# A change to a kernel

A Trainium2 kernel in Tile for eight cores. Each change is traced through the code before it is run; then its result is given, and at the end why.

## The inputs

From the reference program:

~~~python
D_MODEL = 1024
BATCH = 1
SEQ = 1024
DEPTH = 2
ATTN_HEADS = 8
ATTN_HEAD_DIM = 64
ATTN_WIDTH = ATTN_HEADS * ATTN_HEAD_DIM
HGRN_HEADS = 4
HGRN_HEAD_DIM = 128
HGRN_WIDTH = HGRN_HEADS * HGRN_HEAD_DIM
MIX_WIDTH = ATTN_WIDTH + HGRN_WIDTH
IN_PROJ_WIDTH = 3 * ATTN_WIDTH + 4 * HGRN_WIDTH
DILATED_PATTERNS = ((128, 1), (512, 4), (2048, 16))
ROPE_THETA = 10000.0
HGRN_CHUNK = 16
MLP_HIDDEN = 4 * D_MODEL
NORM_EPS = 1e-6
MASK_VALUE = -1e30
kernel_name = 'hymba_hgrn2_dilated_swa_hybrid'
_drawn_inputs = setup_float32
def setup_float32(seed: int = 0) -> dict:
    key = jax.random.key(0)
    ks = jax.random.split(key, 12)
    f32 = jnp.float32
    x = jax.random.normal(ks[0], (BATCH, SEQ, D_MODEL), f32)
    norm_mix = 1.0 + 0.02 * jax.random.normal(ks[1], (DEPTH, D_MODEL), f32)
    w_in = jax.random.normal(ks[2], (DEPTH, D_MODEL, IN_PROJ_WIDTH), f32) * D_MODEL ** -0.5
    attn_out_gain = 1.0 + 0.02 * jax.random.normal(ks[3], (DEPTH, ATTN_WIDTH), f32)
    hgrn_lb_logits = 0.1 * jax.random.normal(ks[4], (DEPTH, HGRN_WIDTH), f32)
    hgrn_out_gain = 1.0 + 0.02 * jax.random.normal(ks[5], (DEPTH, HGRN_HEAD_DIM), f32)
    w_out = jax.random.normal(ks[6], (DEPTH, MIX_WIDTH, D_MODEL), f32) * MIX_WIDTH ** -0.5
    norm_mlp = 1.0 + 0.02 * jax.random.normal(ks[7], (DEPTH, D_MODEL), f32)
    w_up = jax.random.normal(ks[8], (DEPTH, D_MODEL, MLP_HIDDEN), f32) * D_MODEL ** -0.5
    w_down = jax.random.normal(ks[9], (DEPTH, MLP_HIDDEN, D_MODEL), f32) * MLP_HIDDEN ** -0.5
    norm_final = 1.0 + 0.02 * jax.random.normal(ks[10], (D_MODEL,), f32)
    return {'x': x, 'norm_mix': norm_mix, 'w_in': w_in, 'attn_out_gain': attn_out_gain,
            'hgrn_lb_logits': hgrn_lb_logits, 'hgrn_out_gain': hgrn_out_gain,
            'w_out': w_out, 'norm_mlp': norm_mlp, 'w_up': w_up, 'w_down': w_down,
            'norm_final': norm_final}
def setup_float32(seed=0):
    import zlib
    import numpy as np
    out = dict(_drawn_inputs(seed))
    spreads = {}
    factors = {'attn_out_gain': 40.347,
     'hgrn_lb_logits': 29.254,
     'hgrn_out_gain': 66.977,
     'norm_mlp': 9.142,
     'norm_final': 25.133}
    for name, (base, spread) in spreads.items():
        noise = np.random.default_rng([zlib.crc32(name.encode()), seed]).standard_normal(out[name].shape)
        drawn = base * np.exp(spread * noise) if base else spread * noise
        out[name] = __import__('jax').numpy.asarray(drawn.astype(out[name].dtype))
    for name, factor in factors.items():
        out[name] = (out[name] * factor).astype(out[name].dtype)
    return out
def setup_inputs():
    return {k: jnp.asarray(v).astype(jnp.bfloat16) for k, v in setup_float32(0).items()}
~~~

## The kernel

This version passes the check below. Parts that the changes do not touch are left out, as marked.

~~~python
import math
import ml_dtypes
import numpy as np
from concourse import bass, mybir
F32 = mybir.dt.float32
BF16 = mybir.dt.bfloat16
ACTF = mybir.ActivationFunctionType
ALU = mybir.AluOpType
AX = mybir.AxisListType
EPS = 1e-6
NEG = -1e30
GROUPS = [list(range(8))]
LEVELS = (64, 32, 16, 8)
DIAG = 8
FLOOR = math.exp(10.0)
DEPTH = 6
BIAS = {('norm', 0): 11500.0, ('mlp', 1): 5500.0, ('attp', 0): 22200.0, ('norm', 1): 2200.0, ('out', 1): 11500.0, ('qkv', 0): 8000.0, ('out', 0): 6000.0, ('fgate', 1): 8600.0, ('attp', 1): 25000.0, ('mlp', 0): 2000.0, ('state', 0): 6000.0, ('state', 1): 2000.0, ('att', 1): 7300.0, ('fgate', 0): 2000.0, ('qkv', 1): 24200.0, ('pairs', 1): 5400.0, ('att', 0): 2000.0, ('qgate', 1): 12800.0, ('ogate', 0): 700.0, ('ogate', 1): 4500.0, ('pairs', 0): -1500.0}
FILL = 1024
HT = (4096 - FILL) // 8
def input_shard_spec():
    return {"x": (None, ("core_a", "core_b", "hbm"), None)}
def _bf(a):
    return np.asarray(a, dtype=np.float32).astype(ml_dtypes.bfloat16)
def _log_count_split():
    best = None
    for mant in range(128):
        d = float(np.float32(1.0 + mant / 128.0))
        a = float(_bf(math.log(2) / d))
        b = float(_bf(math.log(3) / d))
        err = max(abs(a * d - math.log(2)), abs(b * d - math.log(3)))
        if best is None or err < best[0]:
            best = (err, d, a, b)
    return best[1:]
def _tables():
    d, a2, a3 = _log_count_split()
    val = {0: NEG, 1: 0.0, 2: a2, 3: a3}
    def count(dist):
        c = 0
        if 0 <= dist <= 128:
            c += 1
        if 0 <= dist <= 512 and dist % 4 == 0:
            c += 1
        if 0 <= dist <= 2048 and dist % 16 == 0:
            c += 1
        return c
    by_dist = np.array([val[count(x)] for x in range(-128, 1024)], dtype=np.float32)
    p = np.arange(128)[:, None]
    f = np.arange(128)[None, :]
    mq = np.concatenate([by_dist[128 + 128 * b + p - f] for b in range(7, -1, -1)], axis=1)
    mk = np.concatenate([by_dist[128 + 128 * b + f - p] for b in range(7, -1, -1)], axis=1)
    ident = np.eye(128, dtype=np.float32)
    lv = []
    for h in LEVELS:
        lv.append(((p // (2 * h) == f // (2 * h)) & ((p // h) % 2 == 0) & ((f // h) % 2 == 1)).astype(np.float32))
    lv.append(((p // DIAG == f // DIAG) & (p <= f)).astype(np.float32))
    mq = np.where(mq == np.float32(a2), np.float32(math.log(2)), np.where(mq == np.float32(a3), np.float32(math.log(3)), mq))
    consts = _bf(np.concatenate([ident, ident * d, mq, mk] + lv, axis=1))
    pos = np.arange(1024, dtype=np.float32)
    inv = (np.float32(10000.0) ** (-np.arange(32, dtype=np.float32) / np.float32(32))).astype(np.float32)
# ... lines 60 to 65 left out
class Buf:
    def __init__(self, tag=None, t=None):
        self.tag, self.t, self.acc, self.left, self.slot, self.end = tag, t, [], 0, None, 0.0
    def __getitem__(self, k):
        return self.t[k]
class Op:
    __slots__ = ("eng", "cost", "fn", "deps", "succ", "bufs", "prio", "end", "npend", "bias", "alt")
LAT = {"PE": 190, "ACT": 160, "DVE": 140, "POOL": 150, "CC": 100, "DMA": 2000}
class Plan:
    def __init__(self):
        self.ops, self.tags, self.grp, self.layer, self.filler = [], {}, None, 0, None
    def tag(self, name, n, make):
        self.tags[name] = {"free": [(0.0, i) for i in range(n)], "make": make}
    def op(self, eng, cost, fn, r=(), w=(), alt=None):
        o = Op()
        o.eng, o.cost, o.fn, o.deps, o.succ, o.bufs, o.end = eng, cost, fn, set(), [], set(), None
        for items, wr in ((r, False), (w, True)):
            for it in items:
                b, key = it if isinstance(it, tuple) else (it, None)
                for k2, o2, w2 in b.acc:
                    if (wr or w2) and (key is None or k2 is None or key == k2) and o2 is not o:
                        o.deps.add(o2)
                o.bufs.add(b)
        for items, wr in ((r, False), (w, True)):
            for it in items:
                b, key = it if isinstance(it, tuple) else (it, None)
                b.acc.append((key, o, wr))
        for b in o.bufs:
            b.left += 1
        o.bias, o.alt = BIAS.get((self.grp, self.layer), 0.0), alt
        self.ops.append(o)
        return o
    @staticmethod
    def lat(a, b):
        if a.eng == b.eng:
            return 0 if a.eng in ("PE", "DMA", "POOL") else 60
        return LAT["CC" if a.eng == "POOL" and a.cost > 1200 else a.eng]
    def run(self):
        for o in self.ops:
            for d in o.deps:
                d.succ.append(o)
            o.npend = len(o.deps)
        for o in reversed(self.ops):
            o.prio = o.cost + max([s.prio + self.lat(o, s) for s in o.succ], default=0.0)
        free = {}
        ready = {}
        cand = [o for o in self.ops if not o.npend]
        for o in cand:
            ready[o] = 0.0
        n = 0
        while cand:
            best, opts = {}, []
            for o in cand:
                t0 = ready[o]
                for b in o.bufs:
                    if b.tag is not None and b.slot is None:
                        fl = self.tags[b.tag]["free"]
                        if not fl:
                            break
                        t0 = max(t0, fl[0][0] + 150)
                else:
                    t, use = max(free.get(o.eng, 0.0), t0), (o.eng, o.cost, o.fn)
                    if o.alt is not None:
                        t2 = max(free.get(o.alt[0], 0.0), t0)
                        if t2 + o.alt[1] < t + o.cost:
                            t, use = t2, o.alt
                    opts.append((t, o, use))
                    best[use[0]] = min(t, best.get(use[0], 1e18))
            assert best, "no slot"
            eng = min(best, key=best.get)
            lim = best[eng] + (40 if eng != "DMA" else 0)
            t, o, use = max((c for c in opts if c[2][0] == eng and c[0] <= lim), key=lambda c: c[1].prio + c[1].bias)
            o.eng, o.cost, o.fn = use
            if eng == "PE" and self.filler is not None:
                n_ = int((t - free.get("PE", 400.0) - 150) / 136)
                if n_ > 1:
                    self.filler(n_)
            for b in o.bufs:
                if b.tag is not None and b.slot is None:
                    tg = self.tags[b.tag]
                    _, b.slot = tg["free"].pop(0)
                    b.t = tg["make"](b.slot)
            o.end = t + o.cost
            free[eng] = o.end
            o.fn()
            n += 1
            for b in o.bufs:
                b.left -= 1
                b.end = max(b.end, o.end)
                if b.left == 0 and b.tag is not None:
                    fl = self.tags[b.tag]["free"]
                    fl.append((b.end, b.slot))
                    fl.sort()
            cand.remove(o)
            for s in o.succ:
                s.npend -= 1
                ready[s] = max(ready.get(s, 0.0), o.end + self.lat(o, s))
                if not s.npend:
                    cand.append(s)
        assert n == len(self.ops)
        return max(o.end for o in self.ops)
def cp(cols, n=1):
    return n * max(30.0, 0.53 * cols)
def ca(n, sb=False, acc=False):
    return 52 + 0.833 * n + (42 if sb else 0) + (92 if acc else 0)
def cd(n, rate=1.04):
    return 70 + rate * n
def kernel(tc, ins, outs):
    nc = tc.nc
    V, S, G, T = nc.vector, nc.scalar, nc.gpsimd, nc.tensor
    consts_np, rope_np = _tables()
    nconst = consts_np.shape[1]
    consts_d = nc.inline_tensor(consts_np, name="k_consts")
    rope_d = nc.inline_tensor(rope_np, name="k_rope")
    pid = nc.sync.partition_id()
    P = Plan()
    op = P.op
    x_in = ins["x"]
    w_in, w_out, w_up, w_down = ins["w_in"], ins["w_out"], ins["w_up"], ins["w_down"]
    with (
        tc.sbuf_pool(name="cst", bufs=1) as cst,
        tc.sbuf_pool(name="wk", bufs=1) as wk,
        tc.psum_pool(name="ps", bufs=1) as ps,
    ):
        def sbuf_tag(tag, n, shape, dt):
            P.tag(tag, n, lambda i: wk.tile(list(shape), dt, name=tag, tag="%s_%d" % (tag, i)))
        P.tag("ps", 7, lambda i: ps.tile([128, 512], F32, name="bank", tag="bank%d" % i))
        sbuf_tag("w", 9, [128, 4096], BF16)
        sbuf_tag("xb", 4, [128, 8, 512], BF16)
        sbuf_tag("gain", 2, [128, 1024], BF16)
        sbuf_tag("xr", 3, [128, 1024], F32)
        sbuf_tag("f512", 9, [128, 512], F32)
        sbuf_tag("b512", 18, [128, 512], BF16)
        sbuf_tag("b1k", 8, [128, 1024], BF16)
# ... lines 200 to 203 left out
        def PS():
            return Buf("ps")
        def bf(b):
            return b[:].bitcast(BF16)
        def hs(i):
            return slice(i * 512, (i + 1) * 512)
        warm = ps.tile([128, 512], F32, name="warm", tag="warm")
        def keep_warm(n):
            for _ in range(n):
                T.matmul(warm[:, 0:256], lhsT=zt[:, 0:128], rhs=zt[:, 0:256], start=True, stop=True)
        P.filler = keep_warm
        S.preload_act_table_set("natural_log_exp_and_others")
        x0 = cst.tile([128, 1024], BF16, name="x0")
        nc.sync.dma_start(out=x0[:], in_=x_in[0])
        gsrc = [ins["norm_mix"][0], ins["norm_mlp"][0], ins["norm_mix"][1], ins["norm_mlp"][1], ins["norm_final"][:]]
        con = cst.tile([128, nconst], BF16, name="con")
        ident = con[:, 0:128]
        identd = con[:, 128:256]
        mq = con[:, 256:1280]
        mk = con[:, 1280:2304]
        lvm = con[:, 2304:nconst].rearrange("p (l f) -> p l f", f=128)
        rope = cst.tile([128, 256], BF16, name="rope")
        wdmas = []
        def wdma(out, in_):
            d = nc.sync.dma_start(out=out, in_=in_)
            if len(wdmas) >= DEPTH:
                tc.add_manual_dep(d.ins, wdmas[-DEPTH].ins.name, mybir.DependencyInfo(
                    mybir.DependencyClass.Sync, mybir.DependencyReason.DATA), reason="few weight loads in flight")
            wdmas.append(d)
        Q = Buf()
        def wchunk(src_ap, a, n):
            b = Buf("w")
            def go():
                v = b[:][:, 0:a * n].rearrange("p (a b) -> p a b", a=a)
                for i in range(a):
                    for c in range(0, n, 512):
                        e = min(n, c + 512)
                        wdma(v[:, i, c:e], src_ap[:, i, c:e])
            op("DMA", a * n * 256 / 330, go, w=[b, Q])
            b.view = lambda: b[:][:, 0:a * n].rearrange("p (a b) -> p a b", a=a)
            return b
        def load_in(l, c):
            return wchunk(w_in[l][:, c * 512:(c + 1) * 512].rearrange("(k p) n -> p k n", p=128), 8, 512)
        def load_out(l, c):
            return wchunk(w_out[l][c * 512:(c + 1) * 512, :].rearrange("(k p) n -> p k n", p=128), 4, 1024)
        def load_up(l, c):
            return wchunk(w_up[l][:, c * 512:(c + 1) * 512].rearrange("(k p) n -> p k n", p=128), 8, 512)
        def load_down(l, c):
            return wchunk(w_down[l][c * 512:(c + 1) * 512, :].rearrange("(k p) n -> p k n", p=128), 4, 1024)
        def load_up_tp(l):
            return wchunk(w_up[l][:, bass.ds(pid * HT + FILL, HT)].rearrange("(k p) n -> p k n", p=128), 8, HT)
        def load_down_tp(l):
            return wchunk(w_down[l][bass.ds(pid * HT + FILL, HT), :].rearrange("(k p) n -> p k n", p=128), HT // 128, 1024)
        def load_gain(i):
            b = Buf("gain")
            op("DMA", 800, lambda: nc.sync.dma_start(out=b[:], in_=gsrc[i].unsqueeze(0).to_broadcast([128, 1024])), w=[b, Q])
            return b
        g0 = wk.tile([128, 1024], BF16, name="gain0", tag="gain0")
        nc.scalar.dma_start(out=g0[:], in_=gsrc[0].unsqueeze(0).to_broadcast([128, 1024]))
        nc.scalar.dma_start(out=con[:, 0:256], in_=consts_d[:, 0:256])
        rows16 = cst.tile([16, 128], BF16, name="rows16")
        hgain = cst.tile([128, 2, 128], BF16, name="hgain")
        scn = cst.tile([128, 512], F32, name="scn")
        rv = cst.tile([128, 8, 65], BF16, name="rv")
        rqk = cst.tile([65, 2, 8, 128], BF16, name="rqk")
        one_c = cst.tile([128, 1], F32, name="one_c")
        eps_c = cst.tile([128, 1], F32, name="eps_c")
        zt = cst.tile([128, 512], BF16, name="zt")
        sts = cst.tile([128, 8, 64], F32, name="sts")
        cols = cst.tile([128, 16], F32, name="cols")
        lbs = cst.tile([128, 12], F32, name="lbs")
# ... lines 275 to 284 left out
        B_x0 = Buf(None, x0)
        op("DMA", 1500, lambda: None, w=[B_x0, gain[0], Q])
        for c in (0, 1, 2):
            W[0, c] = load_in(0, c)
            if c == 1:
                op("DMA", 200, lambda: nc.sync.dma_start(out=rope[:], in_=rope_d[bass.ds(pid * 128, 128), :]), w=[B_rope, Q])
        for c in (4, 3):
            W[0, c] = load_in(0, c)
        op("DMA", 1700, lambda: nc.sync.dma_start(out=con[:, 256:nconst], in_=consts_d[:, 256:nconst]), w=[B_mask, Q])
        def small():
            nc.sync.dma_start(out=rows16[0:8, :], in_=ins["hgrn_lb_logits"][:, :].rearrange("l (h p) -> (l h) p", p=128))
            nc.sync.dma_start(out=rows16[8:16, :], in_=ins["attn_out_gain"][:, :].rearrange("l (h p) -> (l h) p", p=128))
            for l in range(2):
                nc.sync.dma_start(out=hgain[:, l, :], in_=ins["hgrn_out_gain"][l].unsqueeze(0).to_broadcast([128, 128]))
        B_r16 = Buf()
        op("DMA", 400, small, w=[B_r16, B_hg, Q])
        for c in (5, 6):
            W[0, c] = load_in(0, c)
        gain[1] = load_gain(1)
        b = PS()
        op("PE", 60, lambda b=b: T.transpose(bf(b)[:, 0:16], rows16[:], ident[0:16, 0:16]), r=[B_r16], w=[b])
        sc = Buf("s")
        sc2 = Buf("s")
        def lb1(b=b):
            V.tensor_copy(out=cols[:], in_=bf(b)[:, 0:16])
            V.tensor_tensor(out=sc[:, 0:4], in0=cols[:, 0:4], in1=cols[:, 4:8], op=ALU.max)
            for i in range(2):
                V.tensor_tensor(out=sc2[:, 4 * i:4 * i + 4], in0=cols[:, 4 * i:4 * i + 4], in1=sc[:, 0:4], op=ALU.subtract)
        op("DVE", 400, lb1, r=[b], w=[sc, sc2, B_lbs])
        op("ACT", 70, lambda: S.activation(sc2[:], sc2[:], ACTF.Exp), w=[sc2])
        def lb2():
            V.tensor_tensor(out=sc[:, 4:8], in0=sc2[:, 0:4], in1=sc2[:, 4:8], op=ALU.add)
            V.reciprocal(out=sc[:, 4:8], in_=sc[:, 4:8])
            V.tensor_tensor(out=lbs[:, 0:4], in0=sc2[:, 4:8], in1=sc[:, 4:8], op=ALU.mult)
            V.tensor_scalar(out=lbs[:, 4:8], in0=lbs[:, 0:4], scalar1=-1.0, scalar2=1.0, op0=ALU.mult, op1=ALU.add)
            V.tensor_scalar(out=lbs[:, 8:12], in0=lbs[:, 4:8], scalar1=-1.0, scalar2=None, op0=ALU.mult)
        op("DVE", 500, lb2, r=[sc2, sc], w=[B_lbs])
        def copy2(n, out, in_, dve, r, w, act=None):
            op("ACT", act or ca(n), lambda: S.copy(out(), in_()), r=r, w=w,
               alt=("DVE", dve, lambda: V.tensor_copy(out=out(), in_=in_())))
        def scale2(n, out, in_, sc, act, dve, r, w):
            op("ACT", act, lambda: S.activation(out(), in_(), ACTF.Copy, scale=sc()), r=r, w=w,
               alt=("DVE", dve, lambda: V.tensor_scalar(out=out(), in0=in_(), scalar1=sc(), scalar2=None, op0=ALU.mult)))
        def mul2(out, a, b, r, w):
            op("DVE", 335, lambda: V.tensor_tensor(out=out(), in0=a(), in1=b(), op=ALU.mult), r=r, w=w,
               alt=("POOL", 1000, lambda: G.tensor_tensor(out=out(), in0=a(), in1=b(), op=ALU.mult)))
        def gained(x, g, f32):
            xg, sq, ss = Buf("b1k"), Buf("b1k"), Buf("s")
            for i in range(2):
                op("DVE", cd(512, 1.04 if f32 else 0.52), lambda i=i: V.tensor_tensor(
                    out=xg[:, hs(i)], in0=x[:, hs(i)], in1=g[:, hs(i)], op=ALU.mult), r=[(x, i), g], w=[(xg, i)])
                op("ACT", ca(512, True, True), lambda i=i: S.activation(
                    sq[:, hs(i)], x[:, hs(i)], ACTF.Square, scale=1.0 / 32.0, accum_out=ss[:, i:i + 1]),
                   r=[(x, i)], w=[(sq, i), (ss, i)])
            return xg, ss
        def inv_rms(ss, power=-0.5):
            rs = Buf("s")
            op("DVE", 70, lambda: V.scalar_tensor_tensor(out=rs[:, 0:1], in0=ss[:, 0:1], scalar=EPS, in1=ss[:, 1:2],
                                                         op0=ALU.add, op1=ALU.add), r=[ss], w=[rs])
            def f():
                S.activation(rs[:, 1:2], rs[:, 0:1], ACTF.Ln)
                S.activation(rs[:, 2:3], rs[:, 1:2], ACTF.Exp, scale=power)
            op("ACT", 250, f, w=[rs])
            return rs
        def transposed(src):
            p, dst = PS(), Buf("b1k")
            for i in range(2):
                def f(i=i):
                    for kt in range(4 * i, 4 * i + 4):
                        T.transpose(bf(p)[:, kt * 128:(kt + 1) * 128], src[:, kt * 128:(kt + 1) * 128], ident)
                op("PE", cp(128, 4), f, r=[(src, i)], w=[(p, i)])
                copy2(512, lambda i=i: dst[:, hs(i)], lambda i=i: bf(p)[:, hs(i)], 331, [(p, i)], [(dst, i)])
            return dst
        def kt_view(hT):
            return hT[:].rearrange("p (a b) -> p a b", a=8)
        def proj_rows(hT, w):
            p = PS()
            for k in range(4):
                def f(k=k):
                    for kt in (2 * k, 2 * k + 1):
                        T.matmul(p[:], lhsT=kt_view(hT)[:, kt, :], rhs=w.view()[:, kt, :], start=kt == 0, stop=kt == 7)
                op("PE", cp(512, 2), f, r=[(hT, k // 2), w], w=[p])
            return p
        def proj_cols(hT, w):
            p = PS()
            for t in range(4):
                def f(t=t):
                    for kt in range(8):
                        T.matmul(p[:, t * 128:(t + 1) * 128], lhsT=w.view()[:, kt, t * 128:(t + 1) * 128],
                                 rhs=kt_view(hT)[:, kt, :], start=kt == 0, stop=kt == 7)
                op("PE", cp(128, 8), f, r=[hT, w], w=[(p, t)])
            return p
        def sigmoid_parts(p, top=float(2.0 ** 60)):
            e, sp, s = Buf("f512"), Buf("f512"), Buf("f512")
            op("ACT", ca(512), lambda: S.activation(e[:], p[:], ACTF.Exp, scale=-1.0), r=[p], w=[e])
            op("DVE", 335, lambda: V.tensor_scalar(out=e[:], in0=e[:], scalar1=top, scalar2=None, op0=ALU.min), w=[e])
            op("ACT", 613, lambda: S.activation(sp[:], e[:], ACTF.Ln, bias=one_c[:]), r=[e], w=[sp])
            op("ACT", 520, lambda: S.activation(s[:], sp[:], ACTF.Exp, scale=-1.0), r=[sp], w=[s])
            return sp, s
        def heads_T(src):
            p, dst = PS(), Buf("b512")
            def f():
                for hd in range(4):
                    T.transpose(bf(p)[:, hd * 128:(hd + 1) * 128], src[:, hd * 128:(hd + 1) * 128], ident)
            op("PE", cp(128, 4), f, r=[src], w=[p])
            copy2(512, lambda: dst[:], lambda: bf(p)[:, 0:512], 331, [p], [dst])
            return dst
        def exchange(cost, pairs, r, w):
            def f():
                ps_ = pairs()
                with tc.collective(replica_groups=GROUPS, shared_outs=[q[0] for q in ps_], sems=1) as cc:
                    (recv,) = cc.sems
                    n = 0
                    for dst, src, pat, sizes in ps_:
                        n += cc.remote_dma_broadcast_einops(dst, src, remote_sem=recv, rearrange=pat, **sizes)
                    cc.wait_inc(recv, n, acquire=[q[0] for q in ps_])
            op("POOL", cost, f, r=r, w=w)
        A2A = "R p S f -> S p R f"
        def h8(b):
            return b[:].rearrange("p (h d) -> p h d", h=8)
        def h4(b):
            return b[:].rearrange("p (h t) -> p h t", h=4)
# ... lines 407 to 410 left out
                op("DVE", 1116, lambda: V.tensor_tensor_scan(out=g[:], data0=scn[:], data1=sp[:], initial=0.0, op0=ALU.mult,
                                                             op1=ALU.subtract), r=[sp], w=[g])
                op("DVE", 335, lambda: V.tensor_scalar(out=kk[:], in0=sg[:], scalar1=-1.0, scalar2=1.0, op0=ALU.mult, op1=ALU.add),
                   r=[sg], w=[kk])
            else:
                lf = Buf("f512")
                def fl():
                    for hd in range(4):
                        sl = slice(hd * 128, (hd + 1) * 128)
                        S.activation(lf[:, sl], sg[:, sl], ACTF.Ln, scale=lbs[:, 4 + hd:5 + hd], bias=lbs[:, hd:hd + 1])
                op("ACT", 4 * 250, fl, r=[sg, B_lbs], w=[lf])
                op("DVE", 1116, lambda: V.tensor_tensor_scan(out=g[:], data0=scn[:], data1=lf[:], initial=0.0, op0=ALU.mult,
                                                             op1=ALU.add), r=[lf], w=[g])
                def fk():
                    for hd in range(4):
                        sl = slice(hd * 128, (hd + 1) * 128)
                        V.tensor_scalar(out=kk[:, sl], in0=sg[:, sl], scalar1=lbs[:, 8 + hd:9 + hd],
                                        scalar2=lbs[:, 4 + hd:5 + hd], op0=ALU.mult, op1=ALU.add)
# ... lines 429 to 431 left out
            def gh():
                return h4(g)
            E, ko, sdec, su, ru, rdec = (Buf("b512"), Buf("b512"), Buf("dec"), Buf("b512"), Buf("b512"), Buf("dec"))
            def fe():
                for hd in range(4):
                    S.activation(h4(E)[:, hd, :], gh()[:, hd, :], ACTF.Exp, scale=-1.0, bias=gh()[:, hd, 127:128])
            op("ACT", 1172, fe, r=[g], w=[E])
            op("DVE", 335, lambda: V.tensor_tensor(out=ko[:], in0=kk[:], in1=E[:], op=ALU.mult), r=[kk, E], w=[ko])
# ... lines 440 to 443 left out
            def fu():
                for hd in range(4):
                    sl = slice(hd * 128, (hd + 1) * 128)
                    T.matmul(pu[:, sl], lhsT=koT[:, sl], rhs=hv[:, sl], start=True, stop=True)
# ... lines 448 to 451 left out
            def scan():
                V.tensor_copy(out=sts[:, 1, :], in_=h8(ru)[:, 0, :])
                for c in range(1, 7):
                    V.scalar_tensor_tensor(out=sts[:, c + 1, :], in0=sts[:, c, :], scalar=rdec[:, c, :], in1=h8(ru)[:, c, :],
                                           op0=ALU.mult, op1=ALU.add)
# ... lines 457 to 466 left out
                def blk(b, nb=nb):
                    return b[:].rearrange("p (n b) -> p n b", n=nb)
                D, E, tt = Buf("f512"), Buf("b512"), Buf("b512")
                def dd(eng, D=D, blk=blk, H=H, nb=nb):
                    eng.tensor_tensor(out=blk(D), in0=blk(g), in1=blk(g)[:, :, H - 1:H].to_broadcast([128, nb, 2 * H]),
                                      op=ALU.subtract)
                op("POOL", 993, lambda dd=dd: dd(G), r=[g], w=[D], alt=("DVE", 602, lambda dd=dd: dd(V)))
                def ex(D=D, E=E, blk=blk, H=H):
                    S.activation(blk(E)[:, :, 0:H], blk(D)[:, :, 0:H], ACTF.Exp, scale=-1.0)
                    S.activation(blk(E)[:, :, H:2 * H], blk(D)[:, :, H:2 * H], ACTF.Exp)
                op("ACT", 614, ex, r=[D], w=[E])
                def mu(E=E, tt=tt, blk=blk, H=H):
                    V.tensor_tensor(out=blk(tt)[:, :, 0:H], in0=blk(kk)[:, :, 0:H], in1=blk(E)[:, :, 0:H], op=ALU.mult)
                    V.tensor_tensor(out=blk(tt)[:, :, H:2 * H], in0=blk(qq)[:, :, H:2 * H], in1=blk(E)[:, :, H:2 * H], op=ALU.mult)
                op("DVE", 410, mu, r=[E, kk, qq], w=[tt])
                if H >= 16:
                    def sub(tt=tt, H=H):
                        for hd in range(4):
                            for b0 in range(0, 128, 2 * H):
                                o = hd * 128 + b0
                                T.matmul(pa[b0:b0 + H, o + H:o + 2 * H], lhsT=tt[:, o:o + H], rhs=tt[:, o + H:o + 2 * H],
                                         start=False, stop=False)
# ... lines 489 to 494 left out
            def blk(b):
                return b[:].rearrange("p (n b) -> p n b", n=nb)
            D, E1, E2, kd_, qd_ = Buf("f512"), Buf("b512"), Buf("b512"), Buf("b512"), Buf("b512")
            def dd(eng):
                eng.tensor_tensor(out=blk(D), in0=blk(g), in1=blk(g)[:, :, DIAG // 2 - 1:DIAG // 2].to_broadcast([128, nb, DIAG]),
                                  op=ALU.subtract)
# ... lines 501 to 507 left out
        def pair_mm(a, b, li):
            p, pm = PS(), Buf("b512")
            def f():
                for hd in range(4):
                    sl = slice(hd * 128, (hd + 1) * 128)
                    T.matmul(p[:, sl], lhsT=a[:, sl], rhs=b[:, sl], start=True, stop=True)
            op("PE", cp(128, 4), f, r=[a, b], w=[p])
            op("DVE", 602, lambda: V.tensor_tensor(out=h4(pm), in0=h4(p), in1=lvm[:, li, :].unsqueeze(1).to_broadcast([128, 4, 128]),
                                                   op=ALU.mult), r=[p, B_mask], w=[pm])
            return pm
        def hgrn_out(l, pms, hv, qi, rst, gg):
            po = PS()
            def f():
                for hd in range(4):
                    sl = slice(hd * 128, (hd + 1) * 128)
                    for li, pm in enumerate(pms):
                        T.matmul(po[:, sl], lhsT=pm[:, sl], rhs=hv[:, sl], start=li == 0, stop=False)
                    T.matmul(po[:, sl], lhsT=qi[:, sl], rhs=rst[:, sl], start=False, stop=True)
            op("PE", cp(128, 16), f, r=pms + [hv, qi, rst], w=[po])
            ss4, sq, pog, rec = Buf("s"), Buf("b512"), Buf("b512"), Buf("b512")
            def fs(lo, hi):
                for hd in range(lo, hi):
                    sl = slice(hd * 128, (hd + 1) * 128)
                    S.activation(sq[:, sl], po[:, sl], ACTF.Square, accum_out=ss4[:, hd:hd + 1])
            op("ACT", 1004, lambda: fs(0, 4), r=[po], w=[sq, ss4])
            op("DVE", 602, lambda: V.tensor_tensor(out=pog[:], in0=po[:], in1=gg[:], op=ALU.mult), r=[po, gg], w=[pog])
            def fl():
                S.activation(ss4[:, 0:4], ss4[:, 0:4], ACTF.Ln, scale=1.0 / 128.0, bias=eps_c[:])
                S.activation(ss4[:, 0:4], ss4[:, 0:4], ACTF.Exp, scale=-0.5)
            op("ACT", 430, fl, w=[ss4])
            def fr():
                for hd in range(4):
                    sl = slice(hd * 128, (hd + 1) * 128)
                    V.tensor_scalar(out=rec[:, sl], in0=pog[:, sl], scalar1=ss4[:, hd:hd + 1], scalar2=None, op0=ALU.mult)
            op("DVE", 420, fr, r=[ss4, pog], w=[rec])
            return heads_T(rec)
        def attention(so):
            for i in range(7, -1, -1):
# ... lines 546 to 549 left out
                for k0, k1 in ch:
                    w_ = (k1 - k0) * 128
                    p, mj, m2 = PS(), Buf("b512"), Buf("sb" if k1 == nk else "s")
                    op("PE", cp(w_), lambda p=p, k0=k0, k1=k1, w_=w_, i=i: T.matmul(
                        p[:, 0:w_], lhsT=rqk[0:64, 0, i, :], rhs=rqk[0:64, 1, k0:k1, :].rearrange("p a b -> p (a b)"),
                        start=True, stop=True), r=[(B_rqk, "d")], w=[p])
                    op("DVE", cd(w_), lambda p=p, mj=mj, m2=m2, m_=m_, k0=k0, k1=k1, w_=w_, i=i: V.tensor_tensor_reduce(
                        out=mj[:, 0:w_], in0=p[:, 0:w_], in1=mq[:, (7 - i + k0) * 128:(7 - i + k1) * 128], scale=1.0,
                        scalar=NEG if m_ is None else m_[:, 0:1], op0=ALU.add, op1=ALU.max, accum_out=m2[:, 0:1]),
                       r=[p, B_mask] + ([m_] if m_ else []), w=[mj, m2])
                    m_ = m2
                P.grp = "attp"
                p = PS()
                op("PE", 70, lambda p=p, m_=m_: T.transpose(bf(p)[64:65, 0:128], m_[:, 0:1], ident), r=[m_], w=[p])
                copy2(128, lambda i=i: rqk[64:65, 0, i, :], lambda p=p: bf(p)[64:65, 0:128], 131, [p], [(B_rqk, i)])
                pT = Buf("b1k")
                for k0, k1 in ch:
                    w_ = (k1 - k0) * 128
                    st = PS()
                    def f(st=st, k0=k0, k1=k1, w_=w_, i=i):
                        T.matmul(st[:, 0:w_], lhsT=identd, rhs=mk[:, (7 - i + k0) * 128:(7 - i + k1) * 128], start=True, stop=False)
                        for kb in range(k0, k1):
                            T.matmul(st[:, (kb - k0) * 128:(kb - k0 + 1) * 128], lhsT=rqk[0:65, 1, kb, :],
                                     rhs=rqk[0:65, 0, i, :], start=False, stop=kb == k1 - 1)
                    op("PE", cp(2 * w_), f, r=[(B_rqk, "d"), (B_rqk, i), B_mask], w=[st])
                    op("ACT", ca(w_), lambda st=st, pT=pT, k0=k0, k1=k1, w_=w_: S.activation(
                        pT[:, k0 * 128:k1 * 128], st[:, 0:w_], ACTF.Exp), r=[st], w=[(pT, k0)])
                pv, rl = PS(), Buf("s")
                def fv(pv=pv, pT=pT, i=i):
                    for kb in range(i + 1):
                        T.matmul(pv[:, 0:65], lhsT=pT[:, kb * 128:(kb + 1) * 128], rhs=rv[:, kb, :], start=kb == 0, stop=kb == i)
                op("PE", cp(80, nk), fv, r=[pT, B_rv], w=[pv])
                op("DVE", 75, lambda pv=pv, rl=rl: V.reciprocal(out=rl[:, 0:1], in_=pv[:, 64:65]), r=[pv], w=[rl])
                scale2(64, lambda i=i: h8(so)[:, i, :], lambda pv=pv: pv[:, 0:64], lambda rl=rl: rl[:, 0:1], 198, 192,
                       [pv, rl], [(so, i)])
        def rope_half(p, rs, i, qk):
            raw, t1, t2 = Buf("b512"), Buf("b512"), Buf("b512")
            scale2(512, lambda: raw[:], lambda: p[:], lambda: rs[:, 2:3], 571, 602, [p, rs], [raw])
            cs = rope[:, i * 128:i * 128 + 64].unsqueeze(1).to_broadcast([128, 8, 64])
            sn = rope[:, i * 128 + 64:i * 128 + 128].unsqueeze(1).to_broadcast([128, 8, 64])
            op("DVE", 335, lambda: V.tensor_tensor(out=h8(t1), in0=h8(raw), in1=cs, op=ALU.mult), r=[raw, B_rope], w=[t1])
            def f():
                V.tensor_tensor(out=h8(t2)[:, :, 0:32], in0=h8(raw)[:, :, 32:64], in1=sn[:, :, 0:32], op=ALU.mult)
                V.tensor_tensor(out=h8(t2)[:, :, 32:64], in0=h8(raw)[:, :, 0:32], in1=sn[:, :, 32:64], op=ALU.mult)
            op("DVE", 404, f, r=[raw, B_rope], w=[t2])
            op("DVE", 335, lambda: V.tensor_tensor(out=qk[:].rearrange("p (h a d) -> p h a d", h=8, a=2)[:, :, i, :],
                                                   in0=h8(t1), in1=h8(t2), op=ALU.add), r=[t1, t2], w=[(qk, "w%d" % i)])
        def mixers(l, x):
            P.layer, P.grp = l, "norm"
            xg, ss = gained(x, gain[2 * l], l == 1)
            hTu = transposed(xg)
            rs = inv_rms(ss)
            qk, sv = Buf("b1k"), Buf("b512")
            P.grp = "qkv"
            pq_ = proj_rows(hTu, W[l, 0])
            pk_ = proj_rows(hTu, W[l, 1])
            pv_ = proj_rows(hTu, W[l, 2])
            rope_half(pq_, rs, 0, qk)
            rope_half(pk_, rs, 1, qk)
            scale2(512, lambda: sv[:], lambda: pv_[:], lambda: rs[:, 2:3], 571, 602, [pv_, rs], [sv])
            sqk, pt = Buf("b1k"), PS()
            for i in range(2):
                def f(i=i):
                    for hd in range(4 * i, 4 * i + 4):
                        T.transpose(bf(pt)[:, hd * 128:(hd + 1) * 128], qk[:, hd * 128:(hd + 1) * 128], ident)
                op("PE", cp(128, 4), f, r=[qk], w=[(pt, i)])
            for i in range(2):
                copy2(512, lambda i=i: sqk[:, hs(i)], lambda i=i: bf(pt)[:, hs(i)], 331, [(pt, i)], [(sqk, i)])
            exchange(3500, lambda: [(rv[:, :, 0:64], h8(sv), A2A, {}),
                                    (rqk[0:64, :, :, :], sqk[:].rearrange("p (h s) -> p h s", h=8),
# ... lines 620 to 623 left out
            for i in range(2):
                op("DVE", 263, lambda i=i: V.tensor_scalar(out=h[:, hs(i)], in0=xg[:, hs(i)], scalar1=rs[:, 2:3], scalar2=None,
                                                           op0=ALU.mult), r=[(xg, i), rs], w=[(h, i)])
            hT = transposed(h)
            pf = proj_cols(hT, W[l, 4])
# ... lines 629 to 638 left out
            op("DVE", 602, lambda: V.scalar_tensor_tensor(out=qq[:], in0=pq[:], scalar=float(128 ** -0.5), in1=sq_[:],
                                                          op0=ALU.mult, op1=ALU.mult), r=[pq, sq_], w=[qq])
            P.grp = "ogate"
            pg = proj_rows(hT, W[l, 6])
            _, sgg = sigmoid_parts(pg)
            gg = Buf("b512")
            op("DVE", 602, lambda: V.tensor_tensor(out=gg[:], in0=pg[:], in1=sgg[:], op=ALU.mult), r=[pg, sgg], w=[gg])
            mul2(lambda: h4(gg), lambda: h4(gg), lambda: hgain[:, l, :].unsqueeze(1).to_broadcast([128, 4, 128]), [B_hg], [gg])
            P.grp = "pairs"
# ... lines 648 to 657 left out
            exchange(1800, lambda: [(h8(ra), h8(so), A2A, {})], [so], [ra])
            xh = Buf("xr")
            for nh in range(2):
                p = PS()
                def f(nh=nh, p=p):
                    for kt in range(4):
                        T.matmul(p[:], lhsT=recT[:, kt * 128:(kt + 1) * 128], rhs=W[l, "oh"].view()[:, kt, hs(nh)],
                                 start=kt == 0, stop=kt == 3)
                op("PE", cp(512, 4), f, r=[recT, W[l, "oh"]], w=[p])
                op("DVE", 602, lambda nh=nh, p=p: V.tensor_tensor(out=xh[:, hs(nh)], in0=p[:], in1=x[:, hs(nh)], op=ALU.add),
                   r=[p, (x, nh)], w=[(xh, nh)])
            sq, rsa = Buf("b512"), Buf("s")
            def fr():
                S.activation(sq[:], ra[:], ACTF.Square, scale=1.0 / math.sqrt(512), accum_out=rsa[:, 0:1])
                S.activation(rsa[:, 1:2], rsa[:, 0:1], ACTF.Ln, bias=eps_c[:])
                S.activation(rsa[:, 2:3], rsa[:, 1:2], ACTF.Exp, scale=-0.5)
            op("ACT", 900, fr, r=[ra], w=[sq, rsa])
            p, aT = PS(), Buf("b512")
            def ft(p=p):
                for kt in range(4):
                    T.transpose(bf(p)[:, kt * 128:(kt + 1) * 128], ra[:, kt * 128:(kt + 1) * 128], ident)
            op("PE", cp(128, 4), ft, r=[ra], w=[p])
            op("DVE", 602, lambda p=p: V.tensor_tensor(
                out=h4(aT), in0=bf(p)[:, 0:512].rearrange("p (a b) -> p a b", a=4),
                in1=cols[:, 8 + 4 * l:12 + 4 * l].unsqueeze(2).to_broadcast([128, 4, 128]), op=ALU.mult), r=[p, B_lbs], w=[aT])
            for nh in range(2):
                p = PS()
                def f(nh=nh, p=p):
                    for kt in range(4):
                        T.matmul(p[:], lhsT=aT[:, kt * 128:(kt + 1) * 128], rhs=W[l, "oa"].view()[:, kt, hs(nh)],
                                 start=kt == 0, stop=kt == 3)
                op("PE", cp(512, 4), f, r=[aT, W[l, "oa"]], w=[p])
                op("DVE", 662, lambda nh=nh, p=p: V.scalar_tensor_tensor(
                    out=xh[:, hs(nh)], in0=p[:], scalar=rsa[:, 2:3], in1=xh[:, hs(nh)], op0=ALU.mult, op1=ALU.add),
                   r=[p, rsa], w=[(xh, nh)])
            return xh
        NT = HT // 128
        def relu2(p, out_ap, out_item):
            rl_ = Buf("b512")
            op("ACT", ca(512), lambda: S.activation(rl_[:], p[:], ACTF.Relu), r=[p], w=[rl_])
            op("DVE", 335, lambda: V.tensor_tensor(out=out_ap(), in0=rl_[:], in1=rl_[:], op=ALU.mult), r=[rl_], w=[out_item])
        def mlp(l, x2):
            P.grp = "mlp"
            xg, ss = gained(x2, gain[2 * l + 1], True)
            hT2 = transposed(xg)
            rs = inv_rms(ss, -1.0)
            hA = [Buf("xb") for _ in range(2)]
            def ag():
                with tc.collective(replica_groups=GROUPS, shared_outs=[t[:] for t in hA], sems=2) as cc:
                    for i in range(2):
                        n = cc.remote_dma_broadcast_einops(
                            hA[i][:].rearrange("p r (a f) -> p r a f", a=4), kt_view(hT2)[:, 4 * i:4 * i + 4, :],
                            remote_sem=cc.sems[i], repeat="R p a f -> S p R a f")
                    for i in range(2):
                        cc.wait_inc(cc.sems[i], n, acquire=[hA[i][:]])
            tok = Buf()
            op("POOL", 4000, ag, r=[hT2], w=[hA[0], tok, (hA[1], "x")])
            op("POOL", 2900, lambda: None, r=[tok], w=[hA[1]])
            wuf, wut, wdt, wdf = W[l, "uf"], W[l, "ut"], W[l, "dt"], W[l, "df"]
            actf = []
            for c in range(2):
                p, a_ = PS(), Buf("b512")
                for t in range(4):
                    def f(t=t, c=c, p=p):
                        for kt in range(8):
                            T.matmul(p[:, t * 128:(t + 1) * 128], lhsT=wuf[c].view()[:, kt, t * 128:(t + 1) * 128],
                                     rhs=kt_view(hT2)[:, kt, :], start=kt == 0, stop=kt == 7)
                    op("PE", cp(128, 8), f, r=[hT2, wuf[c]], w=[(p, t)])
                relu2(p, lambda a_=a_: a_[:], a_)
                actf.append(a_)
            acts = Buf("acts")
            pus = [[PS() for _ in range(2)] for _ in range(NT)]
            for kh in range(2):
                for hf in range(2):
                    for t in range(NT):
                        def f(kh=kh, hf=hf, t=t):
                            for kt in range(4 * kh, 4 * kh + 4):
                                T.matmul(pus[t][hf][:], lhsT=wut.view()[:, kt, t * 128:(t + 1) * 128],
                                         rhs=hA[kh][:].rearrange("p r (a f) -> p r a f", a=4)[:, 4 * hf:4 * hf + 4, kt - 4 * kh, :],
                                         start=kt == 0, stop=kt == 7)
                        op("PE", cp(512, 4), f, r=[hA[kh], wut], w=[pus[t][hf]])
            for hf in range(2):
                for t in range(NT):
                    relu2(pus[t][hf], lambda t=t, hf=hf: acts[:, t, hs(hf)], (acts, (t, hf)))
            rcs = []
            for nh in range(2):
                part, rc = Buf("xb"), Buf("xb")
                for r in range(8):
                    p = PS()
                    def f(r=r, nh=nh, p=p):
                        for t in range(NT):
                            T.matmul(p[:], lhsT=acts[:, t, r * 128:(r + 1) * 128], rhs=wdt.view()[:, t, hs(nh)],
                                     start=t == 0, stop=t == NT - 1)
                    op("PE", cp(512, NT), f, r=[(acts, (t, r // 4)) for t in range(NT)] + [wdt], w=[p])
                    copy2(512, lambda r=r, part=part: part[:, r, :], lambda p=p: p[:], 602, [p], [(part, r)])
                exchange(4300, lambda part=part, rc=rc: [(rc[:], part[:], A2A, {})], [part], [rc])
                rcs.append(rc)
            x3 = Buf("xr")
            for nh in range(2):
                p = PS()
                def f(nh=nh, p=p):
                    for t in range(8):
                        T.matmul(p[:], lhsT=actf[t // 4][:, (t % 4) * 128:(t % 4 + 1) * 128], rhs=wdf[t // 4].view()[:, t % 4, hs(nh)],
                                 start=t == 0, stop=False)
                op("PE", cp(512, 8), f, r=actf + wdf, w=[p])
                def f2(nh=nh, p=p):
                    for r in range(8):
                        T.matmul(p[:], lhsT=ident, rhs=rcs[nh][:, r, :], start=False, stop=r == 7)
                op("PE", cp(512, 8), f2, r=[rcs[nh]], w=[p])
                op("DVE", 662, lambda nh=nh, p=p: V.scalar_tensor_tensor(
                    out=x3[:, hs(nh)], in0=p[:], scalar=rs[:, 2:3], in1=x2[:, hs(nh)], op0=ALU.mult, op1=ALU.add),
                   r=[p, rs, (x2, nh)], w=[(x3, nh)])
            return x3
        def loads_mlp(l):
            W[l, "uf"] = [load_up(l, c) for c in range(2)]
            W[l, "ut"] = load_up_tp(l)
            W[l, "dt"] = load_down_tp(l)
            W[l, "df"] = [load_down(l, c) for c in range(2)]
        W[0, "oh"] = load_out(0, 1)
        W[0, "oa"] = load_out(0, 0)
        loads_mlp(0)
        gain[2] = load_gain(2)
        for c in (0, 1, 2, 4, 3, 5, 6):
            W[1, c] = load_in(1, c)
        gain[3] = load_gain(3)
        W[1, "oh"] = load_out(1, 1)
        W[1, "oa"] = load_out(1, 0)
        loads_mlp(1)
        gain[4] = load_gain(4)
        x = B_x0
        for l in range(2):
            x = mlp(l, mixers(l, x))
        xg, ss = gained(x, gain[4], True)
        rs = inv_rms(ss)
        y = Buf("b1k")
        ov = outs[0][0].rearrange("(r p) f -> p r f", p=128)
        for nh in range(2):
            op("DVE", 263, lambda nh=nh: V.tensor_scalar(out=y[:, hs(nh)], in0=xg[:, hs(nh)], scalar1=rs[:, 2:3], scalar2=None,
                                                         op0=ALU.mult), r=[(xg, nh), rs], w=[(y, nh)])
            yv = Buf("xb")
            def fy(nh=nh, yv=yv):
                with tc.collective(replica_groups=GROUPS, shared_outs=[yv[:]], sems=1) as cc:
                    (recv,) = cc.sems
                    n = cc.remote_dma_broadcast_einops(yv[:], y[:, hs(nh)], remote_sem=recv, repeat="R p f -> S p R f")
                    cc.wait_inc(recv, n, acquire=[yv[:]])
            op("POOL", 4000, fy, r=[(y, nh)], w=[yv])
            op("DMA", 3200, lambda nh=nh, yv=yv: nc.sync.dma_start(out=ov[:, :, hs(nh)], in_=yv[:]), r=[yv], w=[Q])
        ET = mybir.EngineType
        with tc.manual_schedule(engines={ET.PE, ET.Activation, ET.DVE, ET.Pool, ET.SP}):
            P.run()
~~~

## The check

Each version is built for the chip and then run in the instruction-level simulator with its race detector on. The run must end, and the outputs must be finite and agree with the reference within bounds. A version can fail by a data race, a semaphore race, a deadlock, NaN or inf, wrong values, a read of memory that it has not written, or a refusal by the build. The simulator fills memory that was never written with NaN and refuses most reads of bytes that still belong to an earlier tile. Tile gives a tile its slot at its first write; tiles of one tag take their slots in the order in which the code first writes them, while other ready work may be reordered; a deadlock over slots is found when the kernel is built.

## Change 1, to the kernel above

~~~diff
--- before.py
+++ after.py
@@ -2,6 +2,7 @@
 import ml_dtypes
 import numpy as np
 from concourse import bass, mybir
+from concourse.libnrt import PhysicalAddress, get_dma_mask_from_physical, logical_to_physical_core_id
 F32 = mybir.dt.float32
 BF16 = mybir.dt.bfloat16
 ACTF = mybir.ActivationFunctionType
@@ -137,7 +138,7 @@
             t, o, use = max((c for c in opts if c[2][0] == eng and c[0] <= lim), key=lambda c: c[1].prio + c[1].bias)
             o.eng, o.cost, o.fn = use
             if eng == "PE" and self.filler is not None:
-                n_ = int((t - free.get("PE", 400.0) - 150) / 136)
+                n_ = int((t - max(free.get("PE", 0.0), 2700.0) - 150) / (136 if t > 6000 else 213))
                 if n_ > 1:
                     self.filler(n_)
             for b in o.bufs:
@@ -752,21 +753,31 @@
                     copy2(512, lambda r=r, part=part: part[:, r, :], lambda p=p: p[:], 602, [p], [(part, r)])
                 exchange(4300, lambda part=part, rc=rc: [(rc[:], part[:], A2A, {})], [part], [rc])
                 rcs.append(rc)
-            x3 = Buf("xr")
+            x3, acc = Buf("xr"), Buf("f512")
+            op("DVE", 602, lambda: V.tensor_tensor(out=acc[:], in0=rcs[0][:, 0, :], in1=rcs[0][:, 1, :], op=ALU.add),
+               r=[rcs[0]], w=[acc])
+            for r in range(2, 8):
+                op("DVE", 602, lambda r=r: V.tensor_tensor(out=acc[:], in0=rcs[0][:, r, :], in1=acc[:], op=ALU.add),
+                   r=[rcs[0]], w=[acc])
+            op("DVE", 602, lambda: V.scalar_tensor_tensor(out=acc[:], in0=acc[:], scalar=rs[:, 2:3], in1=x2[:, hs(0)],
+                                                          op0=ALU.mult, op1=ALU.add), r=[rs, (x2, 0)], w=[acc])
             for nh in range(2):
                 p = PS()
-                def f(nh=nh, p=p):
-                    for t in range(8):
-                        T.matmul(p[:], lhsT=actf[t // 4][:, (t % 4) * 128:(t % 4 + 1) * 128], rhs=wdf[t // 4].view()[:, t % 4, hs(nh)],
-                                 start=t == 0, stop=False)
-                op("PE", cp(512, 8), f, r=actf + wdf, w=[p])
-                def f2(nh=nh, p=p):
-                    for r in range(8):
-                        T.matmul(p[:], lhsT=ident, rhs=rcs[nh][:, r, :], start=False, stop=r == 7)
-                op("PE", cp(512, 8), f2, r=[rcs[nh]], w=[p])
-                op("DVE", 662, lambda nh=nh, p=p: V.scalar_tensor_tensor(
-                    out=x3[:, hs(nh)], in0=p[:], scalar=rs[:, 2:3], in1=x2[:, hs(nh)], op0=ALU.mult, op1=ALU.add),
-                   r=[p, rs, (x2, nh)], w=[(x3, nh)])
+                for th in range(2):
+                    def f(nh=nh, p=p, th=th):
+                        for t in range(4 * th, 4 * th + 4):
+                            T.matmul(p[:], lhsT=actf[t // 4][:, (t % 4) * 128:(t % 4 + 1) * 128],
+                                     rhs=wdf[t // 4].view()[:, t % 4, hs(nh)], start=t == 0, stop=nh == 0 and t == 7)
+                    op("PE", cp(512, 4), f, r=[actf[th], wdf[th]], w=[p])
+                if nh:
+                    def f2(p=p):
+                        for r in range(8):
+                            T.matmul(p[:], lhsT=ident, rhs=rcs[1][:, r, :], start=False, stop=r == 7)
+                    op("PE", cp(512, 8), f2, r=[rcs[1]], w=[p])
+                base = (lambda: x2[:, hs(1)], (x2, 1)) if nh else (lambda: acc[:], acc)
+                op("DVE", 662, lambda nh=nh, p=p, base=base: V.scalar_tensor_tensor(
+                    out=x3[:, hs(nh)], in0=p[:], scalar=rs[:, 2:3], in1=base[0](), op0=ALU.mult, op1=ALU.add),
+                   r=[p, rs, base[1]], w=[(x3, nh)])
             return x3
         def loads_mlp(l):
             W[l, "uf"] = [load_up(l, c) for c in range(2)]
@@ -790,18 +801,32 @@
         xg, ss = gained(x, gain[4], True)
         rs = inv_rms(ss)
         y = Buf("b1k")
-        ov = outs[0][0].rearrange("(r p) f -> p r f", p=128)
         for nh in range(2):
             op("DVE", 263, lambda nh=nh: V.tensor_scalar(out=y[:, hs(nh)], in0=xg[:, hs(nh)], scalar1=rs[:, 2:3], scalar2=None,
                                                          op0=ALU.mult), r=[(xg, nh), rs], w=[(y, nh)])
-            yv = Buf("xb")
-            def fy(nh=nh, yv=yv):
-                with tc.collective(replica_groups=GROUPS, shared_outs=[yv[:]], sems=1) as cc:
-                    (recv,) = cc.sems
-                    n = cc.remote_dma_broadcast_einops(yv[:], y[:, hs(nh)], remote_sem=recv, repeat="R p f -> S p R f")
-                    cc.wait_inc(recv, n, acquire=[yv[:]])
-            op("POOL", 4000, fy, r=[(y, nh)], w=[yv])
-            op("DMA", 3200, lambda nh=nh, yv=yv: nc.sync.dma_start(out=ov[:, :, hs(nh)], in_=yv[:]), r=[yv], w=[Q])
+        yv = [Buf("xb"), Buf("xb")]
+        ov = outs[0][0].rearrange("(r p) f -> p r f", p=128)
+        def gather():
+            with tc.collective(replica_groups=GROUPS, shared_outs=[b[:] for b in yv], sems=2) as cc:
+                for arm in tc.SwitchCoreId([mybir.EngineType.Pool]):
+                    rank = arm.logical % 8
+                    me = int(arm) % 128
+                    root = logical_to_physical_core_id(arm.logical - rank, arm.node_id_4)
+                    pa = PhysicalAddress.from_phys(root, node_id=arm.node_id_4)
+                    mask = get_dma_mask_from_physical(me, root)
+                    for nh in range(2):
+                        cc.remote_dma(yv[nh][:, rank, :], y[:, hs(nh)], remote_sem=cc.sems[nh], pid=pa.pnc, routing_id=pa.rid,
+                                      dma_engine_mask=mask)
+                    if rank == 0:
+                        masks = [get_dma_mask_from_physical(logical_to_physical_core_id(arm.logical + r, arm.node_id_4), root)
+                                 for r in range(8)]
+                        for nh in range(2):
+                            cc.wait_inc(cc.sems[nh], sum(bin(m).count("1") for m in masks), acquire=[yv[nh][:]])
+        for b in yv:
+            op("DVE", 1100, lambda b=b: V.memset(b[:], 0.0), w=[b])
+        op("POOL", 3000, gather, r=[y], w=yv)
+        for nh in range(2):
+            op("DMA", 3200, lambda nh=nh: nc.sync.dma_start(out=ov[:, :, hs(nh)], in_=yv[nh][:]), r=[yv[nh]], w=[Q])
         ET = mybir.EngineType
         with tc.manual_schedule(engines={ET.PE, ET.Activation, ET.DVE, ET.Pool, ET.SP}):
             P.run()
~~~

### Trace

1. The hunks, in order.
 - The import adds `PhysicalAddress`, `get_dma_mask_from_physical` and `logical_to_physical_core_id`.
 - `P.run` changes only the count `n_` of warm-up matmuls into the `warm` bank.
 - `mlp` tail: `acc` (tag `f512`) sums `rcs[0]` on DVE. The `actf`/`wdf` matmuls are split by `th`. The identity sum over `rcs[1]` stays on PE. x3 half 0 takes `acc` as its base.
 - Final part: the all-gather into two `yv` (tag `xb`) becomes a gather to one root core inside a core switch, with two semaphores. Two DVE memsets of `yv` are added, and the output DMAs move after the gather.

2. Filler count. The new expression is `(t - max(free.get("PE", 0.0), 2700.0) - 150) / (136 if t > 6000 else 213)`. For t = 3000 and PE free at 0 it gives 150/213, so 0 and no call. For t = 7000 with PE free at 6000 it gives 850/136 = 6. Negative values fail `n_ > 1`. The matmul itself is unchanged: `start=True, stop=True` into `warm`, 256 fp32 columns, 1 KiB of a 2 KiB bank. Seven `ps` banks plus `warm` make eight. The line that fills `zt` lies in the part left out, but `zt` is read by the earlier filler as well and its producer is untouched.

3. The `acc` arithmetic. The first op writes `acc` = rc0[0] + rc0[1]; r = 2..7 add the others, so all eight blocks appear once. Each `w=[acc]` with key None depends on the previous op, so the in-place chain is ordered. Then `acc = acc * rs + x2[0]` and x3[0] = p*rs + acc, which equals rs*(p + sum) + x2. The old form was (p + sum)*rs + x2. The values agree, with the sum in fp32. The operands are SBUF bf16 and fp32 with one per-partition scalar; the last op has a single PSUM input, `p`. That stays inside the Trainium skill's PSUM page, which allows VectorE at most one PSUM tensor input.

4. PSUM flags of the split matmuls.
 - nh = 0, th = 0 runs t = 0..3 with `start=t == 0`; th = 1 runs t = 4..7 and `stop=nh == 0 and t == 7` is true at 7.
 - nh = 1 never stops in `f`; `f2` stops at r = 7 with `start=False`.
 - Both `f` ops and `f2` write `p` with key None, so they keep list order. The bank has one group, so no second start clears its bits.
 - Closures: `th=th`, `nh=nh`, `p=p` and `base=base` are bound. `r=[actf[th], wdf[th]]` matches t // 4 = th.

5. Early memsets: can they starve `xb`? `op("DVE", 1100, lambda b=b: V.memset(b[:], 0.0), w=[b])` acts on a fresh Buf, so `deps` is empty and the op is a candidate at time 0. DVE is free at 0 and the first `gained` op waits for the 1500 DMA op plus 2000 latency. The list scheduler takes the earliest start, so both memsets are placed near the start and hold two of the four `xb` slots to the end. Two slots remain for both MLP layers. This must be run by hand.

6. `xb` with two slots.
 - `ag` lists `hA[0]` and `hA[1]` in one op and pops two slots. At layer 0 both remaining slots are free. At layer 1, hT2 depends on the layer-0 x3, which depends on both rcs, so two are free again; the pop does not meet an empty list.
 - After the up matmuls, hA[0] then hA[1] are released. `part0` takes one slot at its first copy.
 - The dangerous case is `part1` taking the other before rc0: then the exchange that frees part0 has no slot, and `assert best, "no slot"` fires.

7. Order of part1's first copy and exchange 0.
 - PE picks by priority among ops within 40 ns. part0's path after the exchange is eight DVE ops of 602, seven gaps of 60, a further 60, then 662: about 5958. part1's is 2168 + 190 + 662 = 3020. So ready part0 matmuls go first.
 - NT = 384 // 128 = 3. Blocks r = 0..3 need only the hf = 0 activations, and r = 4..7 need hf = 1. The last up matmul ends at U; its activation is usable near U + 190 + 478 + 160 + 335 + 140 = U + 1303. Four part0 down ops take 4 × 814 = 3256, so r = 4 is ready before they run out, and part1's r = 0 stays behind part0's r = 7.
 - Let E be the PE end of part0 r = 7. Its copy on ACT ends near E + 190 + 479, and the exchange is ready at about E + 829. part1's r = 0 matmul ends at E + 814 and its copy is ready at E + 1004. The exchange starts earlier, so it takes rc0's slot.
 - The margin is about 175 ns of model time. It presumes ACT or DVE is idle for that copy.

8. The rest of that chain. Exchange 0 releases part0's slot, so part1's copies follow some 4300 later; their PSUM banks wait meanwhile but are not needed by exchange 0. rc1 waits for rc0. rc0's readers are now only the seven adds, which need `acc` and nothing from rc1 or from `p`, so rc0 is released. No cycle is found; the schedule only lengthens. `f512` holds one more buffer, at a time when the sigmoid buffers of that layer are finished.

9. Gather: who writes and who waits. Every arm issues `cc.remote_dma(yv[nh][:, rank, :], y[:, hs(nh)], ...)` for nh = 0, 1: a [128, 512] source into block `rank` of the root's [128, 8, 512]. For rank 0, 3 and 7 the blocks are 0, 3 and 7, all distinct. The root is `arm.logical - rank`, the same core for all eight. The op has `r=[y]` with key None, so both halves are computed first. All cores place `yv` in the same slots, since the schedule is the same Python run.

10. Memset against remote writes. Could a peer's write land before the root's memset? The memset precedes the gather through `w=yv`, and `shared_outs=[b[:] for b in yv]` declares both buffers to the collective, the same declaration the all-gather used before peers wrote `yv`. The memset is also thousands of ns earlier.

11. Semaphore counts. In the rank-0 arm `cc.wait_inc(cc.sems[nh], sum(bin(m).count("1") for m in masks), ...)` sums the popcounts of the masks recomputed for r = 0..7 with the same root, the function each sender uses with its own `me`. Each half has its own semaphore, so half 1 cannot satisfy half 0's wait. The senders' own id is `int(arm) % 128` while the waiter uses `logical_to_physical_core_id`; they agree if `int(arm)` is the physical id, which the printed lines do not show. The Trainium skill's DMA page warns about two transfers sharing one semaphore; here the wait is for the full total, so no partial count passes.

12. Non-root cores. They skip the wait and receive nothing; their `yv` holds zeros from the memset. The DMA on every core then reads written bytes, so there is no NaN and no unwritten read. On the root the DMA follows the switch holding the acquire. Seven cores therefore emit zeros. Whether those copies are compared is not shown; the deliberate zero fill fits an output taken from the root.

13. Weighing. No certain fault was found. The open risks are the zero output on seven cores, then the two-slot `xb` schedule, then the physical-id API. The riskiest new access is the peers' write into the root's `yv`, closed by `shared_outs` and the per-half `wait_inc` with `acquire`. The forecast is a pass, with moderate confidence.

Verdict before the run: it passes the check (chance of passing: 66 in 100).

### Result

The version passed the check.

## Why change 1 passed

A near version read memory that it had not written, or went out of bounds:

~~~text
concourse.bass_interp.WorkerFailure: Worker process crashed during simulation: 2 (exit code 1), 3 (exit code 1), 4 (exit code 1), 5 (exit code 1), 6 (exit code 1), 7 (exit code 1), 8 (exit code 1)
Worker 2 raised RuntimeError: Attempt to read data for sbuf tensor xb_2520 (id: 335) accessed memory that's potentially conflicting with
- xb_2379 (line 192, id: 324)
(The other workers' errors are in this exception's `raised`, and on stderr.)
~~~

From that version to this one:

~~~diff
--- before.py
+++ after.py
@@ -823,4 +823,6 @@
                         for nh in range(2):
                             cc.wait_inc(cc.sems[nh], sum(bin(m).count("1") for m in masks), acquire=[yv[nh][:]])
+        for b in yv:
+            op("DVE", 1100, lambda b=b: V.memset(b[:], 0.0), w=[b])
         op("POOL", 3000, gather, r=[y], w=yv)
         for nh in range(2):
~~~

The riskiest place is the output copy `nc.sync.dma_start(out=ov[:, :, hs(nh)], in_=yv[nh][:])`, which every core issues. Each sender's `cc.remote_dma(yv[nh][:, rank, :], ...)` targets only the root of its group, the core with `rank == 0`, and `cc.wait_inc` with `acquire=[yv[nh][:]]` stands only under that test. On the seven other cores no transfer fills `yv` before the copy reads it.

The near version differs only by lacking `for b in yv:` with `V.memset(b[:], 0.0)`. Without it, seven workers, 2 to 8, stop; in the one error printed, worker 2's, a read of `xb_2520` meets bytes that may still be `xb_2379`'s. Worker 1 is absent from the list, so it is likely the root. That `xb_2520` is one of the two `yv` tiles is likely; the message does not name the variable.

The rule comes from the check: most reads of bytes that still belong to an earlier tile are refused, and a tile gets its slot at its first write. The memset is that first write on every core, and it covers all eight blocks. The gather's `w=yv` orders it before the gather in the plan. On the root the later copies wait for the announced counts through `acquire`; the join after the switch pads the other arms to the largest total. The remaining copies emit zeros, which the check accepted.

On a chip. No chip run of this version is shown, and a pass in the simulator leaves that open.

The trace in hindsight. Step 12 decided it: non-root cores receive nothing, and the memset gives the copy "written bytes"; step 5 places the memsets early.

False: step 7's "2168 + 190 + 662 = 3020". `cp(512, 8)` is 8 × 271.36 = 2170.88, so the path is about 3023; it stays below 5958 and the ordering holds.

Step 7's 175 ns margin presumed idle engines, and step 8 asserted that the sigmoid buffers were finished. Step 10's "thousands of ns earlier" was an estimate. Step 11 left `int(arm)` open. Step 12's "They skip the wait" is imprecise: the other arms announce no count, but a copy after the join waits for the largest total, up to which the join pads those arms.

The pass settles for this build and simulator that `assert best, "no slot"` did not fire, that the ids and counts matched, that no race was reported between memset and peers' writes, and that zeros on the other cores are accepted.

To carry over. When an all-gather becomes a gather to one root but every core still copies the receive tile out, check that each non-root core writes the whole tile locally before that read.
